# A change to a kernel

A Trainium2 kernel in raw Bass. Each change is traced through the code before it is run; then its result is given, and at the end why.

## The inputs

From the reference program:

~~~python
D_MODEL = 1024
BATCH = 1
SEQ = 128
DEPTH = 2
DEC_BATCH = 1
DEC_SEQ = 256
PAST_LEN = 128
GRID_W = 64
N_MIXERS = 2
N_HYENA_LAYERS = (DEPTH + 1) // 2
N_ATTN_LAYERS = DEPTH // 2
SHORT_CONV = 3
FILTER_HIDDEN = 64
N_BANDS = 16
POS_EMB_DIM = 1 + 2 * N_BANDS
DECAY_TARGET = 1e-2
FAST_DECAY_PCT = 0.3
SLOW_DECAY_PCT = 1.5
N_HEADS = 16
HEAD_DIM = D_MODEL // N_HEADS
WIN_ROWS = 8
WIN_COLS = 16
Q_BLOCK = 128
N_GROUPS = 4
EXPERTS_PER_GROUP = 4
N_EXPERTS = N_GROUPS * EXPERTS_PER_GROUP
TOP_K = 2
D_EXPERT = 512
DEEPNORM_ALPHA = (2 * DEPTH) ** 0.25
DEEPNORM_BETA = (8 * DEPTH) ** -0.25
LN_EPS = 1e-5
kernel_name = 'hybrid_hyena_natten_hmoe_diffusion_step'
~~~

The reference program's inputs, by name, type and shape:

~~~text
x_prompt: float32 [1, 128, 1024]
x_sample: float32 [1, 256, 1024]
cache_k: float32 [1, 1, 16, 128, 64]
cache_v: float32 [1, 1, 16, 128, 64]
c: float32 [1, 1024]
c_ctx: float32 [1024]
w_ada: float32 [2, 1024, 6144]
b_ada: float32 [2, 6144]
ln_g: float32 [2, 2, 1024]
ln_b: float32 [2, 2, 1024]
hy_w_in: float32 [1, 1024, 3072]
hy_b_in: float32 [1, 3072]
hy_conv_w: float32 [1, 3, 3072]
hy_conv_b: float32 [1, 3072]
hy_f_w1: float32 [1, 33, 64]
hy_f_b1: float32 [1, 64]
hy_f_w2: float32 [1, 64, 64]
hy_f_b2: float32 [1, 64]
hy_f_w3: float32 [1, 64, 2048]
hy_f_freq: float32 [1, 64]
hy_decay: float32 [1, 2048]
hy_d: float32 [1, 1024]
hy_w_out: float32 [1, 1024, 1024]
hy_b_out: float32 [1, 1024]
na_w_qkv: float32 [1, 1024, 3072]
na_b_qkv: float32 [1, 3072]
na_rpb: float32 [1, 16, 15, 31]
na_w_out: float32 [1, 1024, 1024]
na_b_out: float32 [1, 1024]
moe_w_group: float32 [2, 1024, 4]
moe_b_group: float32 [2, 4]
moe_w_expert: float32 [2, 1024, 16]
moe_b_expert: float32 [2, 16]
moe_w_up: float32 [2, 16, 1024, 1024]
moe_w_down: float32 [2, 16, 512, 1024]
~~~

## The kernel

This version passes the check below. Parts that the changes do not touch are left out, as marked.

~~~python
import itertools
import math
from contextlib import ExitStack
import numpy as np
import concourse.bass as bass
from concourse import mybir
D = 1024
KT = D // 128
PROMPT, SAMPLE = 128, 256
TOK = PROMPT + SAMPLE
TT = TOK // 128
COND = [0, 1, 1]
DEPTH = 2
HEADS, DH = 16, 64
PAST = 128
GRID_W, ROWS, WIN_ROWS, WIN_COLS = 64, SAMPLE // 64, 8, 16
PAIRS = HEADS // 2
# ... lines 18 to 43 left out
W_AT, W_SLOT, W_COUNT, W_PREV = {}, [], [], []
def place_weights():
    free, held, last, loads = list(range(RING)), [], {}, {}
    for name in LOAD_ORDER:
        n = PIECES.get(name, 1)
        W_AT[name] = len(W_SLOT)
# ... lines 50 to 67 left out
def ending(l):
    return [(f"out{l}_00", 1), (f"out{l}_01", 1), (f"out{l}_10", 1), (f"xf{l}_0", 2), (f"out{l}_11", 1), (f"logit{l}_0", 1), (f"tok{l}_0", 2),
            (f"out{l}_20", 1), (f"xf{l}_1", 2), (f"out{l}_21", 1), (f"logit{l}_1", 1), (f"tok{l}_1", 2),
            (f"gf{l}", 1), (f"xf{l}_2", 2), (f"logit{l}_2", 1), (f"tok{l}_2", 2), (f"rank{l}", 1)]
G_AT = {}
_at = 0
for _name, _n in [("mlp0", 1), ("decay0", 1), ("decay1", 1), ("mlp1", 1), ("decay2", 1), ("decay3", 1),
                  ("cond0", 1), ("filt0", 4), ("cond0_sum", 1), ("cond1", 1), ("filt1", 4), ("cond1_sum", 1),
                  ("cond2", 1), ("filt2", 4), ("cond2_sum", 1), ("cond3", 1), ("cond3_sum", 1), ("xm0", 8),
                  *[p for s in range(IN_W) for p in ((f"in_{s}", 4), *([(f"filtK{q}", 4) for q in range(3)] if s == 0 else []))
                    if s < 5],
# ... lines 79 to 91 stand in the diff
            shift = bank - G_AT[fixed] % 8
    return (g + shift) % 8
V_ADA, V_CC, V_CS, V_BQK = 0, 96, 104, 112
V_BIN, V_CW, V_CB = 128, 152, 224
V_LNG, V_LNB = 248, 280
V_COLS = 312
# ... lines 98 to 174 left out
def build(nc, A, y_prompt, y_sample, new_k, new_v):
# ... lines 176 to 180 left out
    with ctx:
        origin = (nc.sbuf_base + 31) // 32 * 32
        def at(name, shape, offset, dt=f32):
            return nc.alloc_sbuf_tensor_at(name, shape, dt, offset=origin + offset)
        RA = RING * 16384
        RX0 = RA + 12288 + 12384
        RTOK = RX0 + 12384
        RK = RTOK + 12288
        RM = RK + 24576
# ... lines 190 to 193 left out
        hT = at("hT", [128, KT, TOK], RA)
# ... lines 195 to 204 left out
        Y = at("Y", [128, 3, 2, D], RA)
        kT = at("kT", [128, KT, TOK], RA + 12288)
# ... lines 207 to 209 left out
        dabs = at("dabs", [128, 2 * D], RX0)
# ... lines 211 to 213 left out
        tok = at("tok", [128, TT, D], RTOK)
        fw3 = at("fw3", [128, D], RTOK)
# ... lines 216 to 228 left out
        decay = at("decay", [128, 3, 2 * D], RK)
        K = at("K", [128, 3, 2, D], RK)
        rows = at("rows", [128, 2, D], RK)
        row_beta = at("row_beta", [128, D], RA + 12288)
        rows_moe = at("rows_moe", [128, 3, D], RK + 8192)
        PT = at("PT", [128, 2, 2, 384], RK)
        bm = at("bm", [128, 3, 2, 384], RK + 6144)
        vctx = at("vctx", [128, D], RK + 15360)
# ... lines 237 to 244 stand in the diff
        Lg = at("Lg", [128, TT, 20], RM + 768)
        ohg = at("ohg", [128, TT, 4], RM + 1024)
        o1 = at("o1", [128, TT, 4], RM + 1088)
        o2 = at("o2", [128, TT, 4], RM + 1152)
# ... lines 249 to 259 left out
        order_key, order_rank, order_at, base_new = (at(n, [128, EXPERTS], RM + 3520 + 64 * i)
                                                     for i, n in enumerate(("order_key", "order_rank", "order_at", "base_new")))
# ... lines 262 to 285 left out
        ohk = at("ohk", [128, TOK], RM + 13312)
        arow_at = [at("arow0", [128, 2, 512], RS + 12288 + 4096), at("arow1", [128, 2, 512], RS + 12288)]
        ytmp = [at("tmp", [128, 2, 512], RM + 10240), at("ytmp1", [128, 2, 512], RS + 12288 + 4096)]
        tmp = ytmp[0]
# ... lines 290 to 295 stand in the diff
        first = at("first", [128, V_COLS + 136], o); o += 4 * V_COLS + 544
        VT, ident, cols = first[:, 0:V_COLS], first[:, V_COLS:V_COLS + 128], first[:, V_COLS + 128:V_COLS + 136]
        mod = [at(f"mod{l}", [128, 48, 2], o + 384 * l) for l in range(2)]; o += 768
        scond = at("scond", [128, KT, 32], o); o += 1024
# ... lines 300 to 307 left out
        ps = [ctx.enter_context(nc.psum_tensor(f"bank{i}", [128, 512], f32)) for i in range(8)]
# ... lines 309 to 312 left out
        group_ready = sem("group_ready")
        evacuated = [sem(f"evacuated{b}") for b in range(8)]
        first_in, x_in, filt_in, rows_in, rows_moe_in, moe_in, att_in, dft_in, skip_in, skip_ready = (
            sem(n) for n in ("first_in", "x_in", "filt_in", "rows_in", "rows_moe_in", "moe_in", "att_in", "dft_in", "skip_in", "skip_ready"))
        scond_ready, mod_ready, scond_zero = sem("scond_ready"), sem("mod_ready"), sem("scond_zero")
# ... lines 318 to 335 left out
        s_ready, max_ready, p_ready, rden_ready, t_ready, pv_done, o_evac, bias_in, pad_ready = (
            sem(n) for n in ("s_ready", "max_ready", "p_ready", "rden_ready", "t_ready", "pv_done", "o_evac",
                             "bias_in", "pad_ready"))
        pt_ready = [sem(f"pt_ready{i}") for i in range(2)]
        scaled = [sem(f"scaled{i}") for i in range(2)]
        bias_in = [sem(f"bias_in{i}") for i in range(3)]
        kv_out = sem("kv_out")
# ... lines 343 to 361 left out
        def w_view(i, k, n):
            return ring[W_SLOT[i]][:, :].rearrange("p (k n) -> p k n", k=k)
        def cond_rows(l):
            return ring[W_SLOT[W_AT[f"sb{l}"]]]
        def summand(q, c):
            return cond_rows(0)[:, 3 * D:4 * D] if c == 0 else w_view(W_AT["dot0_9"], 4, D)[:, q, :]
# ... lines 368 to 371 left out
        def wait_weights(eng, i):
            eng.wait_ge(w_loaded[W_SLOT[i]], 16 * W_COUNT[i])
        def wait_group(eng, g):
            eng.wait_ge(group_ready, g + 1)
        def wait_evacuated(eng, g):
            eng.wait_ge(evacuated[g % 8], g // 8 + 1)
        def wait_all_evacuated(eng, end):
            for g in range(end - 8, end):
                wait_evacuated(eng, g)
        @block.sync
        def _(sp):
            def last_group(j):
                for seg, _, _ in COND_SEG:
                    if j == W_AT[seg]:
                        return G_AT[seg]
                for l in range(DEPTH):
                    if 0 <= j - W_AT[f"out{l}"] < OUT_W:
                        return G_AT[f"out{l}_2{j - W_AT[f'out{l}']}"]
                for s in range(IN_W):
                    if j == W_AT[f"in_{s}"]:
# ... lines 392 to 398 stand in the diff
                    return
                for l in range(DEPTH):
                    m = W_AT[f"moe{l}"]
                    if m <= j < m + MOE_W:
                        sp.wait_ge(expert_done[l], (j - m) // 3 + 1)
                        return
                    if j == W_AT[f"sb{l}"]:
# ... lines 406 to 408 left out
                    for r, n in enumerate(DOTS[l]):
                        if j == W_AT[f"dot{l}_{n}"]:
# ... lines 411 to 415 left out
                sp.wait_ge(group_ready, last_group(j) + 1)
            def load(i, src, k):
                wait_slot_free(i)
                sp.dma_start(w_view(i, k, 4096 // k), src.rearrange("(k p) n -> p k n", p=128)
                             ).then_inc(w_loaded[W_SLOT[i]], 16)
            def load_biases():
                sp.wait_ge(ln_done, TT * 2)
                sp.wait_ge(rows_landed, 1)
                for m in range(2 * PAIRS):
                    if m >= 3:
                        sp.wait_ge(max_ready, 2 * (PAIRS + m - 2))
                    sp.dma_start(bm[:, m % 3, :, 0:SAMPLE], A["na_bias"][m]).then_inc(bias_in[m % 3], 16)
            def experts(l):
                up, down = A["moe_w_up"][l], A["moe_w_down"][l]
                first = W_AT[f"moe{l}"]
                def piece(i, src):
                    sp.dma_start(w_view(i, 4, 1024), src.rearrange("o (k p) n -> p (o k) n", p=128)
                                 ).then_inc(w_loaded[W_SLOT[i]], 16)
                S = moe_sems[l]
                def wait_used(i):
                    e, c = divmod(i, 3)
# ... lines 437 to 441 left out
                for i in range(MOE_W):
# ... lines 443 to 456 left out
                    elif i == RING or i == RING + 1:
                        sp.wait_ge(group_ready, G_AT[f"out{l}_21"] + 1)
                        if l == 1:
                            sp.wait_ge(kv_out, 32)
                    elif i == RING + 2:
                        sp.wait_ge(group_ready, G_AT[f"tok{l}_2"] + 2)
# ... lines 463 to 471 left out
            def rows_after_experts(l):
                sp.wait_ge(expert_done[l], EXPERTS - 1)
                for src, r in ((A["ln_g"][l, 1], 1), (A["ln_b"][l, 1], 2)):
                    sp.dma_start(rows_moe[:, r, :], bass.AP(src.tensor, src.offset, [[0, 128], [1, D]])).then_inc(rows_moe_in, 16)
# ... lines 476 to 503 left out
            sp.dma_start(dabs[0:1, :], bass.AP(A["hy_decay"].tensor, A["hy_decay"].offset, [[0, 1], [1, 2 * D]])).then_inc(dabs_in, 16)
            for d in range(2):
                sp.dma_start(fw3[d * FH:(d + 1) * FH, :], A["hy_f_w3"][0][:, d * D:(d + 1) * D]).then_inc(filt_in, 16)
# ... lines 507 to 512 left out
            for name in LOAD_ORDER[LOAD_ORDER.index("in_0"):LOAD_ORDER.index("out0")]:
                load_named(name)
                if name == "in_0":
                    sp.dma_start(dft[:], A["k_dft"]).then_inc(dft_in, 16)
                    sp.wait_ge(group_ready, G_AT["decay3"] + 1)
                    sp.dma_start(skip[0:1, :], bass.AP(A["hy_d"].tensor, A["hy_d"].offset, [[D, 1], [1, D]])).then_inc(skip_in, 16)
# ... lines 519 to 543 left out
        def _(pool):
# ... lines 545 to 584 left out
            def load_rows(l, bias):
                row_to_all(rows[:, 0, :], bias, D).then_inc(rows_in, 16)
                row_to_all(rows[:, 1, :], A["ln_g"][l, 0], D).then_inc(rows_in, 16)
            def load_beta(l):
                row_to_all(row_beta[:], A["ln_b"][l, 0], D).then_inc(rows_in, 16)
            def moe_side(l):
# ... lines 591 to 601 left out
                for t in range(TT):
                    for h in range(2):
                        wait_evacuated(pool, G_AT[f"tok{l}_{t}"] + h)
# ... lines 605 to 609 left out
                def picks_link(ins):
                    ins.then_inc(S["picks_step"], 1)
# ... lines 612 to 636 left out
                pool.wait_ge(evacuated[G_AT[f"gf{l}"] % 8], G_AT[f"gf{l}"] // 8 + 1)
# ... lines 638 to 645 left out
            pool.wait_ge(group_ready, G_AT["inv"] + KT)
# ... lines 647 to 650 left out
            pool.dma_start(kctxT[:], A["cache_kT"].rearrange("(k p) t -> p k t", p=128)).then_inc(att_in, 16)
            pool.dma_start(vctx[:].rearrange("t (h d) -> t h d", d=DH),
                           A["cache_v"][0, 0].rearrange("h t d -> t h d")).then_inc(att_in, 16)
            row_to_all(bv[:], A["na_b_qkv"][:, 2 * D:3 * D], D).then_inc(att_in, 16)
            pool.wait_ge(rows_landed, 1)
            nc.gpsimd.memset(bm[:, :, :, SAMPLE:], 0.0).then_inc(pad_ready, 1)
# ... lines 657 to 663 stand in the diff
            load_rows(1, A["na_b_out"])
            load_beta(1)
            moe_side(1)
            pool.wait_ge(rows_moe_in, 64)
# ... lines 668 to 671 left out
                pool.wait_ge(prompt_scaled, h + 1)
                nc.gpsimd.tensor_tensor(x[:, 0, hs], x[:, 0, hs], rows_moe[:, 2, hs], ALU.add).then_inc(prompt_done, 1)
        @block.tensor
        def _(pe):
# ... lines 676 to 681 stand in the diff
            def cond_rows_of(k):
                name, l, n0 = COND_SEG[k]
                i = W_AT[name]
                out = bank(G_AT[name])
                wait_weights(pe, i)
                w = w_view(i, 8, 512)
                for j in range(KT):
                    q = slice(32 * (j % 4), 32 * (j % 4) + 32)
                    last = mm(out[q, :], scond[:, j, :], w[:, j, :], j < 4, j >= 4)
                last.then_inc(group_ready, 1)
            def cond_sum_of(k):
                name, l, n0 = COND_SEG[k]
                out = bank(G_AT[f"{name}_sum"])
                wait_evacuated(pe, G_AT[name])
                for f in range(4):
                    last = mm(out[:, 2 * f:2 * f + 2], arow_at[l][:, n0 % 2, f * 128:(f + 1) * 128], cond_sum[:])
                last.then_inc(group_ready, 1)
            def gates(name, l, first_col, conds=(0, 1)):
                for c in conds:
                    for h in range(2):
                        g = G_AT[name] + 2 * (c - conds[0]) + h
                        out = bank(g)
                        for j in range(4):
                            col = mod[l][:, first_col + 4 * h + j, c:c + 1]
                            last = mm(out[:, j * 128:(j + 1) * 128], col.to_broadcast([128, 128]), ident[:])
                        last.then_inc(group_ready, 1)
            def transpose_tiles(name, src, count):
                for j in range(count):
                    out = bank(G_AT[name] + j)
                    for t in range(TT):
                        last = nc.tensor.transpose(out[:, t * 128:(t + 1) * 128], src[:, t, j * 128:(j + 1) * 128], ident[:])
                    last.then_inc(group_ready, 1)
            def turn_tile(name, src, t):
                for h in range(2):
                    out = bank(G_AT[name] + h)
                    for j in range(4):
                        last = nc.tensor.transpose(out[:, j * 128:(j + 1) * 128], src(4 * h + j, t), ident[:])
                    last.then_inc(group_ready, 1)
            def x_block(j, t):
                return x[:, t, j * 128:(j + 1) * 128]
            def to_tokens(name, src):
                for t in range(TT):
                    for h in range(2):
# ... lines 725 to 727 left out
                        last.then_inc(group_ready, 1)
            pe.wait_ge(mlp_in, 16)
            mm(bank(G_AT["mlp0"])[0:FH, 0:TOK], fw1, feat).then_inc(group_ready, 1)
            pe.wait_ge(row_ready, 1)
            pe.wait_ge(ones_ready, 1)
            def spread_decay(c):
                mm(bank(G_AT[f"decay{c}"])[:, :], ones[:], dabs[0:1, 512 * c:512 * c + 512]).then_inc(group_ready, 1)
            def filter_taps(t):
                for h in range(2):
                    for d in range(2):
                        f = slice(d * FH, (d + 1) * FH)
                        mm(bank(G_AT[f"filt{t}"] + 2 * h + d)[:, :], mh2[f, t * 128:(t + 1) * 128],
                           fw3[f, h * 512:(h + 1) * 512]).then_inc(group_ready, 1)
# ... lines 741 to 743 left out
            mm(bank(G_AT["mlp1"])[:, 0:TOK], fw2, mh1[:]).then_inc(group_ready, 1)
# ... lines 745 to 761 left out
            def spectrum_into(out, q, h, cos_src, sin_src):
                cs = slice(h * 512, (h + 1) * 512)
                for r, src in enumerate((cos_src, sin_src)):
# ... lines 765 to 770 left out
                    last.then_inc(group_ready, 1)
            pe.wait_ge(x_in, 32)
            transpose_tiles("xm0", x, KT)
            for s in range(IN_W):
                i = W_AT[f"in_{s}"]
                w = w_view(i, 8, 512)
                if s == 0:
                    pe.wait_ge(in0_half, 16)
                    for k in range(KT):
# ... lines 780 to 782 left out
                        for f in range(4):
                            last = mm(bank(G_AT["in_0"] + f)[:, 0:TOK], w[:, k, f * 128:(f + 1) * 128], hT0[:, k, :], k == 0, k == KT - 1)
                            if k == KT - 1:
                                last.then_inc(group_ready, 1)
                else:
                    wait_weights(pe, i)
                for f in range(4 if s > 0 else 0):
# ... lines 790 to 792 left out
                    last.then_inc(group_ready, 1)
                if s == 0:
# ... lines 795 to 799 left out
                    for h in range(2):
                        cs = slice(h * 512, (h + 1) * 512)
                        for r, src in enumerate((hsum, hdif)):
                            for k in range(2):
                                mm(bank(G_AT[f"filtK{1 + h}"] + 2 * r + k)[:, :], (Cs, Ss)[r][:, k, 0:128], src[:, 1 + k, cs]
                                   ).then_inc(group_ready, 1)
# ... lines 806 to 824 left out
            def sample_back(j):
# ... lines 826 to 831 left out
                last.then_inc(group_ready, 1)
# ... lines 833 to 843 left out
            pe.wait_ge(mod_ready, 2)
            gates("gm0", 0, 16)
            wait_all_evacuated(pe, G_AT["out0_00"])
            def project_out(l, src):
                def half(t, h):
# ... lines 849 to 854 left out
                    last.then_inc(group_ready, 1)
                def turn(t):
                    for h in range(2):
# ... lines 858 to 861 left out
                        last.then_inc(group_ready, 1)
                def logits(t):
# ... lines 864 to 868 left out
                    last.then_inc(group_ready, 1)
# ... lines 870 to 885 left out
                pe.wait_ge(mod_ready, (3, 5)[l])
# ... lines 887 to 892 left out
                last.then_inc(group_ready, 1)
# ... lines 894 to 896 left out
            def moe(l):
# ... lines 898 to 901 left out
                wait_evacuated(pe, G_AT[f"tok{l}_1"] + 1)
# ... lines 903 to 915 left out
                last.then_inc(group_ready, 1)
                wait_evacuated(pe, G_AT[f"logit{l}_2"])
                for h in range(2):
                    wait_evacuated(pe, G_AT[f"tok{l}_2"] + h)
# ... lines 920 to 939 left out
                def expert(e, nb, base):
# ... lines 941 to 969 left out
                    mm(ps[0][0:2, 0:2], ident[:, 0:2], ident[:, 0:2]).then_inc(expert_done[l], 1)
# ... lines 971 to 994 left out
                for h in range(2):
                    last = mm(ps[6 + h][:, :], eye_alpha[:], x[:, 2, 512 * h:512 * h + 512], True, False)
# ... lines 997 to 1017 left out
            turn_tile("xm1_0", x_block, 0)
            pe.wait_ge(norm_done, 2 * TT + 4)
            turn_tile("xm1_1", x_block, 1)
            pe.wait_ge(norm_done, 2 * TT + 6)
            turn_tile("xm1_2", x_block, 2)
# ... lines 1023 to 1025 left out
            for s in range(4):
                i = W_AT[f"qkv_{s}"]
                wait_weights(pe, i)
                w = w_view(i, 8, 512)
                for f in range(4):
                    out = bank(G_AT["qk"] + 4 * s + f)
# ... lines 1032 to 1062 stand in the diff
                    for i in range(2):
                        last = mm(S[i][:, 0:PROMPT], q[i], kT[d[i], j, 0:PROMPT])
                else:
                    for i in range(2):
                        mm(S[i][:, 0:SAMPLE], q[i], kT[d[i], j, PROMPT:TOK])
                    for i in range(2):
                        last = mm(S[i][:, SAMPLE:SAMPLE + PAST], q[i], kctxT[d[i], j, :])
                last.then_inc(s_ready, 1)
            def flip(u):
                pe.wait_ge(scaled[0], u + 1)
# ... lines 1073 to 1081 stand in the diff
            def weigh(u):
                t, j = divmod(u, PAIRS)
                quad = u // 4
# ... lines 1085 to 1091 stand in the diff
                        hs = slice((2 * j + i) * DH, (2 * j + i + 1) * DH)
# ... lines 1093 to 1104 stand in the diff
            moe(1)
        @block.scalar
        def _(act):
            act.wait_ge(first_in, 16)
# ... lines 1109 to 1111 left out
            def cond_rows_copied(k):
# ... lines 1113 to 1115 left out
                nc.scalar.activation(arow_at[l][:, n0 % 2, :], ps[bank_of(g)][:, :], ACT.Copy).then_inc(evacuated[g % 8], 1)
            def cond_sum_copied(k):
# ... lines 1118 to 1120 left out
                nc.scalar.activation(mod[l][:, 4 * n0:4 * n0 + 4, :].rearrange("p f c -> p (f c)"), ps[bank_of(g)][:, 0:8],
                                     ACT.Copy).then_inc(evacuated[g % 8], 1)
            def decays(t):
                nc.scalar.activation(decay[:, t, :], dabs[:], ACT.Exp, scale=cols[:, t:t + 1]).then_inc(decay_ready, 1)
# ... lines 1125 to 1141 left out
            def condition_rows(l):
                wait_weights(act, W_AT[f"sb{l}"])
                both = cond_rows(l)[:, 0:2 * D]
                nc.scalar.activation(both, both, ACT.Silu).then_inc(sb_ready, 1)
            def spectrum_copied(q, r, h, g):
                wait_group(act, g)
                nc.scalar.activation(K[:, q, r, h * 512:(h + 1) * 512], ps[bank_of(g)][:, :], ACT.Copy).then_inc(evacuated[g % 8], 1)
            def modulate_odd(name, l, shift, scale, dst=hT):
                for j in range(1, KT, 2):
# ... lines 1151 to 1155 left out
                    last.then_inc(evacuated[g % 8], 1)
            act.wait_ge(mod_ready, 1)
# ... lines 1158 to 1161 left out
            def middle_tap(n):
                wait_evacuated(act, G_AT[f"in_{n // 4}"] + n % 4)
                before = acc_before(n)
                if before is not None and before < 2 * KT:
                    act.wait_ge(z_used, before + 1)
                elif before is not None:
                    act.wait_ge(u_ready, before - 2 * KT + 1)
# ... lines 1169 to 1176 left out
            for n in range(24):
# ... lines 1178 to 1184 left out
                last.then_inc(evacuated[g % 8], 1)
# ... lines 1186 to 1201 left out
            for n in range(6):
                g = G_AT["ut"] + n
                wait_group(act, g)
                nc.scalar.activation(tok[:, n // 2, (n % 2) * 512:(n % 2 + 1) * 512], ps[bank_of(g)][:, :], ACT.Copy
                                     ).then_inc(evacuated[g % 8], 1)
# ... lines 1207 to 1215 left out
            def center_tile(n, t):
                act.wait_ge(mean_ready, TT * n + t + 1)
                spans = [(x[:, t, hs], hs) for hs in (slice(0, 512), slice(512, 1024))] if n % 2 == 0 else bank_spans(t)
                for i, (src, cs) in enumerate(spans):
                    ins = nc.scalar.activation(x[:, t, cs], src, ACT.Identity, bias=sd[:, 2, t:t + 1], scale=sd[:, 0, t:t + 1])
                    if len(spans) == 2 or i % 2 == 1:
                        ins.then_inc(norm_done, 1)
            def modulate_upper(name, l, shift, scale, t):
# ... lines 1224 to 1229 left out
                last.then_inc(evacuated[g % 8], 1)
            def rows_of(l, t):
                for h in range(2):
                    g = G_AT[f"tok{l}_{t}"] + h
                    wait_group(act, g)
                    nc.scalar.activation(tok[:, t, :].rearrange("a (j m p) -> a m j p", j=4, m=KT)[:, 4 * h:4 * h + 4, :, :],
                                         ps[bank_of(g)][:, :].rearrange("a (m j p) -> a m j p", m=4, j=4), ACT.Copy
                                         ).then_inc(evacuated[g % 8], 1)
            def moe(l):
# ... lines 1239 to 1248 left out
                nc.scalar.activation(gate_s[:].rearrange("p c n -> p (c n)"), ps[bank_of(g)][:, :], ACT.Copy).then_inc(evacuated[g % 8], 1)
                nc.scalar.activation(eye_alpha[:], ident[:], ACT.Copy, scale=ALPHA).then_inc(eye_ready, 1)
# ... lines 1251 to 1253 left out
                nc.scalar.activation(ex[:], ex[:], ACT.Exp).then_inc(ex_done, 1)
                act.wait_ge(spread_ready, 2 * l + 1)
                for k in range(2):
                    nc.scalar.activation(wk_all[:, k, :], ps[6 + k][:, 0:TOK], ACT.Copy).then_inc(spread_evac, 1)
# ... lines 1258 to 1260 left out
                def result(g):
                    act.wait_ge(S["y_ready"], g + 1)
                    act.wait_ge(S["yg_ready"], g * 2 + 2)
                    nc.scalar.activation(ysb[:], ps[1][:, 0:256], ACT.Copy).then_inc(S["ysb_ready"], 1)
                act.wait_ge(spread_ready, 2 * l + 2)
                for k in range(2):
                    nc.scalar.activation(pos_all[:, k, :], ps[6 + k][:, 0:TOK], ACT.Copy).then_inc(spread_evac, 1)
# ... lines 1268 to 1293 left out
                if l == 0:
                    act.wait_ge(mod_ready, 4)
                    modulate_upper("xm1_1", 1, 0, 8, 1)
                    modulate_upper("xm1_2", 1, 0, 8, 2)
                for b in range(2):
                    act.wait_ge(S[f"rows{b}_in"], ((total >> 1) + 1) * 16)
                nc.scalar.activation(sd[:, 1, 0:1], credit[:, 7:8], ACT.Copy).then_inc(rows_landed, 1)
            act.wait_ge(eps_ready, 1)
            act.wait_ge(mod_ready, 2)
            moe(0)
            condition_rows(1)
            for j in range(KT):
                g = G_AT["qk"] + KT + j
# ... lines 1307 to 1324 stand in the diff
                    m = slice(2 * u + i, 2 * u + i + 1)
                    act.wait_ge(max_ready, 2 * u + i + 1)
# ... lines 1327 to 1333 stand in the diff
                                                   scale=-1.0, accum_out=den[:, m])
                    ins.then_inc(p_ready, 1)
            def turned(u):
                n = 128 if u < PAIRS else 384
# ... lines 1338 to 1348 stand in the diff
            act.wait_ge(kv_out, 32)
        @block.vector
        def _(dve):
            v = nc.vector
            steps = [0]
            def link(ins):
                steps[0] += 1
                ins.then_inc(dve_step, 1)
# ... lines 1357 to 1361 left out
            v.tensor_reduce(cond_sum[:], ident[:].rearrange("p (j m) -> p m j", m=32)[:, 0:2, :], AX, ALU.add
# ... lines 1363 to 1378 left out
            def dot_row(l, r):
                p, q = divmod(r, 4)
                n = DOTS[l][p]
                i = W_AT[f"dot{l}_{n}"]
# ... lines 1383 to 1387 left out
                for c in range(2):
                    ins = v.tensor_tensor_reduce(scratch, w_view(i, 4, D)[:, q, :], cond_rows(l)[:, c * D:(c + 1) * D], 1.0, 0.0,
                                                 ALU.mult, ALU.add, mod[l][:, 4 * n + q, c:c + 1])
                    if q == 3 and c == 1:
                        ins.then_inc(dot_done, 1)
# ... lines 1393 to 1404 left out
            for n in range(2):
# ... lines 1406 to 1409 left out
                v.tensor_scalar(arg, ps[bank_of(g)][p, 0:TOK], fcol[p, n:n + 1], fcol[p, 2:3], ALU.add, ALU.mult
                                ).then_inc(evacuated[g % 8], 1)
# ... lines 1412 to 1417 left out
                for c in (2 * n, 2 * n + 1):
                    g = G_AT[f"decay{c}"]
                    wait_group(dve, g)
                    v.tensor_copy(dabs[:, 512 * c:512 * c + 512], ps[bank_of(g)][:, :]).then_inc(evacuated[g % 8], 1)
            for t in range(TT):
                dve.wait_ge(decay_ready, t + 1)
                for h in range(2):
# ... lines 1425 to 1429 left out
                    for d in range(2):
                        wait_group(dve, g + d)
                        v.tensor_tensor(ftmp[n % 2][:, d, :], ps[bank_of(g + d)][:, :],
                                        decay[:, t, d * D + h * 512:d * D + (h + 1) * 512], ALU.mult
                                        ).then_inc(evacuated[(g + d) % 8], 1)
# ... lines 1435 to 1441 left out
            def sample_spectrum(h):
                hs = slice(h * 512, (h + 1) * 512)
                for r in range(2):
# ... lines 1445 to 1449 left out
                    v.tensor_tensor(odd, a, b, ALU.subtract).then_inc(evacuated[g % 8], 1)
            cond_done(0, 0, 16, G_AT["cond3_sum"] + 1)
            v.memset(credit[:, 3:4], 0.0).then_inc(mod_ready, 1)
            def gates(name):
                for n in range(4):
                    g = G_AT[name] + n
                    wait_group(dve, g)
                    v.tensor_copy(gate[:, n // 2, (n % 2) * 512:(n % 2 + 1) * 512], ps[bank_of(g)][:, :]).then_inc(evacuated[g % 8], 1)
            def modulate_even(name, l, shift, scale, dst=hT):
                for j in range(0, KT, 2):
# ... lines 1460 to 1464 left out
                    last.then_inc(evacuated[g % 8], 1)
            dve.wait_ge(mod_ready, 1)
# ... lines 1467 to 1492 left out
            for n in range(6):
# ... lines 1494 to 1503 left out
                v.tensor_tensor(Y[:, q, 1, hs], uc[:, :], K[:, q, 1, hs], ALU.mult).then_inc(evacuated[gc % 8], 1)
                dve.wait_ge(evacuated[gc % 8], gc // 8 + 1)
                v.tensor_tensor(ytmp[n % 2][:, 1, :], us[:, :], K[:, q, 0, hs], ALU.mult).then_inc(evacuated[(gc + 1) % 8], 1)
# ... lines 1507 to 1520 left out
            v.memset(credit[:, 4:5], 0.0).then_inc(mod_ready, 1)
            dve.wait_ge(mod_ready, 2)
            cond_done(0, 40, 48, None)
            v.memset(credit[:, 4:5], 0.0).then_inc(mod_ready, 1)
            for j in range(KT):
# ... lines 1526 to 1528 left out
                v.tensor_tensor(yT[:, j, PROMPT:].rearrange("p (m s) -> p s m", s=2),
                                ps[bank_of(g)][:, PROMPT:TOK].rearrange("p (s m) -> p s m", s=2),
                                x0T[:, j, PROMPT + 2:PROMPT + 2 + SAMPLE].rearrange("p (m s) -> p s m", s=2), ALU.mult
                                ).then_inc(evacuated[g % 8], 1)
# ... lines 1533 to 1545 left out
            def modulate_lower(name, l, shift, scale, t, half=0):
# ... lines 1547 to 1553 left out
                last.then_inc(evacuated[g % 8], 1)
            def add_logits(l, t):
# ... lines 1556 to 1558 left out
                ins = v.tensor_tensor(Lg[:, t, :], ps[bank_of(g)][:, 0:20], br[:], ALU.add)
                ins.then_inc(evacuated[g % 8], 1)
                dve.wait_ge(evacuated[g % 8], g // 8 + 1)
            def residual(l):
# ... lines 1563 to 1573 left out
                def add_projection(t):
                    for h in range(OUT_W):
# ... lines 1576 to 1578 left out
                        v.tensor_tensor(tmp[:, h, :], ps[bank_of(g)][:, :], gate[:, COND[t], hs], ALU.mult).then_inc(evacuated[g % 8], 1)
# ... lines 1580 to 1602 left out
            def moe(l):
# ... lines 1604 to 1642 left out
                v.scalar_tensor_tensor(out=pos[:], in0=nbase[:, 16:32].unsqueeze(1).to_broadcast([128, TT, 16]),
                                       scalar=float(SLOT_TOK), in1=rk, op0=ALU.mult, op1=ALU.add).then_inc(evacuated[g % 8], 1)
# ... lines 1645 to 1654 left out
                def turned(src):
                    v.transpose(xgT[:].rearrange("p m s -> p (m s)"), src).then_inc(S["xgT_ready"], 1)
# ... lines 1657 to 1737 left out
                for t in range(TT):
                    spans = bank_spans(t)
                    for i, (src, _) in enumerate(spans):
# ... lines 1741 to 1745 left out
                if l == 0:
                    cond_done(1, 0, 16, G_AT["cond8_sum"] + 1)
                    v.memset(credit[:, 4:5], 0.0).then_inc(mod_ready, 1)
# ... lines 1749 to 1751 left out
            modulate_lower("xm1_0", 1, 0, 8, 0)
            modulate_lower("xm1_0", 1, 0, 8, 0, 1)
            modulate_lower("xm1_1", 1, 0, 8, 1)
            modulate_lower("xm1_2", 1, 0, 8, 2)
# ... lines 1756 to 1760 left out
            for j in range(KT):
                g = G_AT["qk"] + j
                wait_group(dve, g)
                v.tensor_scalar(qT[:, j, :], ps[bank_of(g)][:, 0:TOK], VT[:, V_BQK + j:V_BQK + j + 1], DH ** -0.5,
                                ALU.add, ALU.mult).then_inc(evacuated[g % 8], 1)
                for r in (2 * j, 2 * j + 1):
                    dot_row(1, r)
            for r in range(2 * KT, DOT_ROWS[1]):
                dot_row(1, r)
# ... lines 1770 to 1796 stand in the diff
                                                     ALU.add, ALU.min, m)
                    ins.then_inc(max_ready, 1)
            def reciprocals(u):
# ... lines 1800 to 1826 stand in the diff
            moe(1)
            dve.wait_ge(rows_moe_in, 64)
            for src, hs in bank_spans(2):
                link(v.scalar_tensor_tensor(out=x[:, 2, hs], in0=src, scalar=mv[:, 2, 0:1], in1=rows_moe[:, 1, hs],
# ... lines 1831 to 1847 left out
_OUTS = [("y_prompt", (1, PROMPT, D)), ("y_sample", (1, SAMPLE, D)),
         ("new_k", (1, 1, HEADS, PROMPT, DH)), ("new_v", (1, 1, HEADS, PROMPT, DH))]
def kernel(**inputs):
# ... lines 1851 to 1855 left out
    arrays["cache_kT"] = np.ascontiguousarray(arrays.pop("cache_k")[0, 0].transpose(0, 2, 1).reshape(D, PAST))
# ... lines 1857 to 1867 left out
~~~

## The check

Each version is built for the chip and then run in the instruction-level simulator with its race detector on. The run must end, and the outputs must be finite and agree with the reference within bounds. A version can fail by a data race, a semaphore race, a deadlock, NaN or inf, wrong values, a read of memory that it has not written, or a refusal by the build. The simulator fills memory that was never written with NaN and refuses most reads of bytes that still belong to an earlier tile.

## Change 1, to the kernel above

~~~diff
--- before.py
+++ after.py
@@ -79,13 +79,19 @@
                   ("cond4", 1), ("in_5", 4), ("cond4_sum", 1), ("cond5", 1),
                   ("ut", 6), ("cond5_sum", 1), ("cond6", 1), *[(f"dft{n}", 2) for n in range(6)], ("cond6_sum", 1),
                   ("inv", 8), ("gm0", 4), *ending(0),
-                  ("cond7", 1), ("cond8", 1), ("cond7_sum", 1), ("cond8_sum", 1), ("xm1_0", 2), ("xm1_1", 2), ("xm1_2", 2), ("qk", 16), ("v", 6), ("kctx", 2), ("gm1a", 2), ("gm1b", 2), *ending(1)]:
+                  ("cond7", 1), ("cond8", 1), ("cond7_sum", 1), ("cond8_sum", 1), ("xm1_0", 2), ("xm1_1", 2), ("xm1_2", 2), ("qk", 16),
+                  ("v_00", 1), ("v_10", 1), ("kctx", 2), ("v_01", 1), ("gm1a", 2), ("v_02", 1), ("v_11", 1), ("v_12", 1), ("gm1b", 2),
+                  *ending(1)]:
     G_AT[_name] = _at
     _at += _n
 APART = {G_AT[f"cond{k}{part}"]: k - 7 for k in (7, 8) for part in ("", "_sum")}
+V_ORDER = [(0, 0), (1, 0), (0, 1), (0, 2), (1, 1), (1, 2)]
+SIDE_AT, SIDE_END, SIDE_BANKS = G_AT["v_00"], G_AT["out1_00"], (2, 3, 5)
 def bank_of(g):
     if g in APART:
         return APART[g]
+    if SIDE_AT <= g < SIDE_END:
+        return SIDE_BANKS[(g - SIDE_AT) % 3]
     shift = 0
     for first, fixed, bank in (("out0_00", "xf0_2", 4), ("xm1_0", "xm1_0", 0), ("out1_00", "xf1_2", 4)):
         if g >= G_AT[first]:
@@ -237,8 +243,8 @@
         dft = at("dft", [128, DFT_COLS], RM)
         kctxT = at("kctxT", [128, KT, 128], RM)
         P = at("P", [128, 3, 2, 384], RM + 4096)
+        Pp = at("Pp", [128, 3, 2, 128], RM + 4096)
         nmax = at("nmax", [128, 48], RM + 13312)
-        bv = at("bv", [128, D], RM + 8192)
         kst = at("kst", [128, D], RK + 20480)
         wr = at("wr", [128, KT, 20], RM)
         br = at("br", [128, 20], RM + 640)
@@ -290,6 +296,7 @@
         o = RS
         x = at("x", [128, TT, D], o); o += 12288
         gate = at("gate", [128, 2, D], o)
+        bv = at("bv", [128, D], o + 4096)
         gate_s = at("gate_s", [128, 2, 256], o + 4096)
         yg = at("yg", [128, 2, 256], o + 6144)
         skip = at("skip", [128, D], o); o += 8192
@@ -392,7 +399,7 @@
                         return G_AT[f"in_{s}"] + 3
                 for s in range(QKV_W):
                     if j == W_AT[f"qkv_{s}"]:
-                        return G_AT["qk"] + 4 * s + 3 if s < 4 else G_AT["v"] + TT * (s - 4) + TT - 1
+                        return G_AT["qk"] + 4 * s + 3 if s < 4 else G_AT[f"v_{s - 4}2"]
             def wait_slot_free(i):
                 j = W_PREV[i]
                 if j is None:
@@ -657,7 +664,7 @@
             for u in range(TT * PAIRS):
                 n = 128 if u < PAIRS else 384
                 pool.wait_ge(rden_ready, u + 1)
-                p = P[:, u % 3, 0, 0:n]
+                p = Pp[:, u % 3, 0, :] if u < PAIRS else P[:, u % 3, 0, 0:n]
                 nc.gpsimd.tensor_scalar_mul(p, p, den[:, 2 * u:2 * u + 1]).then_inc(scaled[0], 1)
             pool.wait_ge(o_evac, 6)
             pool.wait_ge(kv_out, 32)
@@ -676,6 +683,12 @@
             def bank(g):
                 if g >= 8:
                     wait_evacuated(pe, g - 8)
+                if SIDE_AT + 3 <= g < SIDE_END:
+                    wait_evacuated(pe, g - 3)
+                elif SIDE_AT <= g < SIDE_END:
+                    for before in range(SIDE_AT - 8, SIDE_AT):
+                        if bank_of(before) == bank_of(g):
+                            wait_evacuated(pe, before)
                 return ps[bank_of(g)]
             def mm(out, lhsT, rhs, first=True, last=True):
                 return nc.tensor.matmul(out, lhsT, rhs, start=first, stop=last)
@@ -1032,31 +1045,26 @@
                     for k in range(KT):
                         last = mm(out[:, 0:TOK], w[:, k, f * 128:(f + 1) * 128], hT[:, k, :], k == 0, k == KT - 1)
                     last.then_inc(group_ready, 1)
-            for h in range(2):
-                i = W_AT[f"qkv_{4 + h}"]
-                wait_weights(pe, i)
-                w = w_view(i, 8, 512)
-                for t in range(TT):
-                    out = bank(G_AT["v"] + TT * h + t)
-                    for k in range(KT):
-                        last = mm(out[:, :], hT[:, k, t * 128:(t + 1) * 128], w[:, k, :], k == 0, k == KT - 1)
+            def new_keys():
+                for h in range(2):
+                    out = bank(G_AT["kctx"] + h)
+                    for j in range(4):
+                        last = nc.tensor.transpose(out[:, j * 128:(j + 1) * 128], kT[:, 4 * h + j, 0:128], ident[:])
                     last.then_inc(group_ready, 1)
-            for h in range(2):
-                out = bank(G_AT["kctx"] + h)
-                for j in range(4):
-                    last = nc.tensor.transpose(out[:, j * 128:(j + 1) * 128], kT[:, 4 * h + j, 0:128], ident[:])
-                last.then_inc(group_ready, 1)
-            pe.wait_ge(mod_ready, 5)
-            gates("gm1a", 1, 16, (0,))
-            gates("gm1b", 1, 16, (1,))
-            wait_all_evacuated(pe, G_AT["out1_00"])
-            pe.wait_ge(att_in, 48)
             units = TT * PAIRS
             def scores(u):
                 t, j = divmod(u, PAIRS)
-                if u >= 2:
-                    pe.wait_ge(p_ready if u - 2 < PAIRS else max_ready, 2 * (u - 1))
-                S = [ps[2 * (u % 2) + i] for i in range(2)]
+                if u == 0:
+                    wait_all_evacuated(pe, SIDE_AT)
+                elif u <= PAIRS:
+                    pe.wait_ge(p_ready, 2 * u)
+                elif u >= PAIRS + 2:
+                    pe.wait_ge(max_ready, 2 * (u - 1))
+                if u == PAIRS:
+                    pe.wait_ge(att_in, 48)
+                if u == PAIRS + 1:
+                    wait_all_evacuated(pe, SIDE_END)
+                S = [ps[2 * (u % 2) + i] if t > 0 else ps[i] for i in range(2)]
                 d = [slice(DH * i, DH * i + DH) for i in range(2)]
                 q = [qT[d[i], j, t * 128:(t + 1) * 128] for i in range(2)]
                 if t == 0:
@@ -1073,9 +1081,12 @@
                 pe.wait_ge(scaled[1], u + 1)
                 if u >= 1:
                     pe.wait_ge(pt_ready[0], u)
-                    pe.wait_ge(pt_ready[1], u)
+                if u > PAIRS:
+                    pe.wait_ge(pt_ready[1], u - PAIRS)
                 for i in range(2):
-                    for c in range(1 if u < PAIRS else 3):
+                    if u < PAIRS:
+                        last = nc.tensor.transpose(ps[4][:, i * 128:(i + 1) * 128], Pp[:, u % 3, i, :], ident[:])
+                    for c in range(0 if u < PAIRS else 3):
                         cs = slice(c * 128, (c + 1) * 128)
                         last = nc.tensor.transpose(ps[4 + i][:, cs], P[:, u % 3, i, cs], ident[:])
                 last.then_inc(t_ready, 1)
@@ -1085,7 +1096,10 @@
                 if u % 4 == 0 and quad >= 2:
                     pe.wait_ge(o_evac, quad - 1)
                 pe.wait_ge(pt_ready[0], u + 1)
-                pe.wait_ge(pt_ready[1], u + 1)
+                if u >= PAIRS:
+                    pe.wait_ge(pt_ready[1], u + 1 - PAIRS)
+                if t == 0:
+                    wait_evacuated(pe, G_AT[f"v_{j // 4}0"])
                 values = [tok[:, 0, :]] if t == 0 else [tok[:, 1, :], tok[:, 2, :], vctx[:, :]]
                 for c, val in enumerate(values):
                     for i in range(2):
@@ -1093,12 +1107,38 @@
                         last = mm(ps[6 + quad % 2][DH * i:DH * i + DH, (u % 4) * 128:(u % 4 + 1) * 128], val[:, hs],
                                   PT[:, u % 2, i, c * 128:(c + 1) * 128], c == 0, c == len(values) - 1)
                 last.then_inc(pv_done, 1)
-            for n in range(units + 3):
+            for s in range(len(V_ORDER) * KT):
+                h, t = V_ORDER[s // KT]
+                k = s % KT
+                n = (s - 6) // 4
+                if s == 2 * KT:
+                    new_keys()
+                if s == 3 * KT:
+                    pe.wait_ge(mod_ready, 5)
+                    gates("gm1a", 1, 16, (0,))
+                if s >= 6 and s % 4 == 2:
+                    if n < PAIRS:
+                        scores(n)
+                    if 0 <= n - 2 < PAIRS:
+                        weigh(n - 2)
+                if s >= 12 and s % 4 == 0 and n - 1 < PAIRS:
+                    flip(n - 1)
+                if s == 44:
+                    scores(PAIRS)
+                if k == 0:
+                    i = W_AT[f"qkv_{4 + h}"]
+                    out = bank(G_AT[f"v_{h}{t}"])
+                    wait_weights(pe, i)
+                last = mm(out[:, :], hT[:, k, t * 128:(t + 1) * 128], w_view(i, 8, 512)[:, k, :], k == 0, k == KT - 1)
+                if k == KT - 1:
+                    last.then_inc(group_ready, 1)
+            gates("gm1b", 1, 16, (1,))
+            for n in range(PAIRS + 1, units + 3):
                 if n < units:
                     scores(n)
-                if 0 <= n - 2 < units:
+                if PAIRS <= n - 2 < units:
                     flip(n - 2)
-                if 0 <= n - 3 < units:
+                if PAIRS <= n - 3 < units:
                     weigh(n - 3)
             pe.wait_ge(o_evac, 6)
             project_out(1, qT)
@@ -1307,18 +1347,25 @@
                 wait_group(act, g)
                 nc.scalar.activation(kT[:, j, :], ps[bank_of(g)][:, 0:TOK], ACT.Identity,
                                      bias=VT[:, V_BQK + KT + j:V_BQK + KT + j + 1]).then_inc(evacuated[g % 8], 1)
-            for g in (G_AT["v"], G_AT["v"] + TT):
-                wait_evacuated(act, g)
-            act.dma_start(new_v[0, 0].rearrange("h t d -> t h d"), tok[:, 0, :].rearrange("t (h d) -> t h d", d=DH)
-                          ).then_inc(kv_out, 16)
-            for h in range(2):
-                g = G_AT["kctx"] + h
-                wait_group(act, g)
-                nc.scalar.activation(kst[:, h * 512:(h + 1) * 512], ps[bank_of(g)][:, :], ACT.Copy).then_inc(evacuated[g % 8], 1)
-            for h in range(2):
-                wait_evacuated(act, G_AT["kctx"] + h)
-            act.dma_start(new_k[0, 0].rearrange("h t d -> t h d"), kst[:].rearrange("t (h d) -> t h d", d=DH)
-                          ).then_inc(kv_out, 16)
+            def keys_out():
+                for h in range(2):
+                    g = G_AT["kctx"] + h
+                    wait_group(act, g)
+                    nc.scalar.activation(kst[:, h * 512:(h + 1) * 512], ps[bank_of(g)][:, :], ACT.Copy).then_inc(evacuated[g % 8], 1)
+                for h in range(2):
+                    wait_evacuated(act, G_AT["kctx"] + h)
+                act.dma_start(new_k[0, 0].rearrange("h t d -> t h d"), kst[:].rearrange("t (h d) -> t h d", d=DH)
+                              ).then_inc(kv_out, 16)
+            def values_out():
+                for h in range(2):
+                    wait_evacuated(act, G_AT[f"v_{h}0"])
+                act.dma_start(new_v[0, 0].rearrange("h t d -> t h d"), tok[:, 0, :].rearrange("t (h d) -> t h d", d=DH)
+                              ).then_inc(kv_out, 16)
+            def gates_copied(name, c):
+                for h in range(2):
+                    g = G_AT[name] + h
+                    wait_group(act, g)
+                    nc.scalar.activation(gate[:, c, h * 512:(h + 1) * 512], ps[bank_of(g)][:, :], ACT.Copy).then_inc(evacuated[g % 8], 1)
             units = TT * PAIRS
             def exponentials(u):
                 for i in range(2):
@@ -1327,7 +1374,7 @@
                     if u < PAIRS:
                         if u >= 3 and i == 0:
                             act.wait_ge(t_ready, u - 2)
-                        ins = nc.scalar.activation(P[:, u % 3, i, 0:128], ps[2 * (u % 2) + i][:, 0:128], ACT.Exp,
+                        ins = nc.scalar.activation(Pp[:, u % 3, i, :], ps[i][:, 0:128], ACT.Exp,
                                                    bias=nmax[:, m], accum_out=den[:, m])
                     else:
                         ins = nc.scalar.activation(P[:, u % 3, i, :], P[:, u % 3, i, :], ACT.Exp, bias=nmax[:, m],
@@ -1338,11 +1385,27 @@
                 act.wait_ge(t_ready, u + 1)
                 if u >= 2:
                     act.wait_ge(pv_done, u - 1)
-                nc.scalar.activation(PT[:, u % 2, 0, 0:n], ps[4][:, 0:n], ACT.Copy).then_inc(pt_ready[0], 1)
-            for n in range(units + 2):
+                if u < PAIRS:
+                    nc.scalar.activation(PT[:, u % 2, :, 0:128], ps[4][:, 0:256].rearrange("p (i n) -> p i n", i=2), ACT.Copy
+                                         ).then_inc(pt_ready[0], 1)
+                else:
+                    nc.scalar.activation(PT[:, u % 2, 0, :], ps[4][:, 0:384], ACT.Copy).then_inc(pt_ready[0], 1)
+            for n in range(PAIRS + 1):
+                if n == 3:
+                    keys_out()
+                if n == 4:
+                    values_out()
+                if n == 5:
+                    gates_copied("gm1a", 0)
+                exponentials(n)
+                if n >= 1:
+                    turned(n - 1)
+            wait_evacuated(act, G_AT["v_12"])
+            gates_copied("gm1b", 1)
+            for n in range(PAIRS + 1, units + 2):
                 if n < units:
                     exponentials(n)
-                if n >= 2:
+                if n - 2 >= PAIRS:
                     turned(n - 2)
             act.wait_ge(mod_ready, 5)
             moe(1)
@@ -1770,27 +1833,22 @@
             cond_done(1, 16, 48, None)
             v.memset(credit[:, 4:5], 0.0).then_inc(mod_ready, 1)
             dve.wait_ge(att_in, 48)
-            for n in range(6):
-                g = G_AT["v"] + n
-                h, t = divmod(n, TT)
+            def values(n):
+                h, t = V_ORDER[n]
+                g = G_AT[f"v_{h}{t}"]
                 hs = slice(h * 512, (h + 1) * 512)
                 wait_group(dve, g)
                 v.tensor_tensor(tok[:, t, hs], ps[bank_of(g)][:, :], bv[:, hs], ALU.add).then_inc(evacuated[g % 8], 1)
-            for c, name in enumerate(("gm1a", "gm1b")):
-                for h in range(2):
-                    g = G_AT[name] + h
-                    wait_group(dve, g)
-                    v.tensor_copy(gate[:, c, h * 512:(h + 1) * 512], ps[bank_of(g)][:, :]).then_inc(evacuated[g % 8], 1)
             units = TT * PAIRS
             def maximum(u):
                 dve.wait_ge(s_ready, u + 1)
                 for i in range(2):
-                    S, m = ps[2 * (u % 2) + i], nmax[:, 2 * u + i:2 * u + i + 1]
+                    S, m = ps[2 * (u % 2) + i] if u >= PAIRS else ps[i], nmax[:, 2 * u + i:2 * u + i + 1]
                     if u < PAIRS:
                         ins = v.reduce_max(m, S[:, 0:PROMPT], AX, negate=True)
                     else:
                         if i == 0:
-                            dve.wait_ge(t_ready, u - 2)
+                            dve.wait_ge(t_ready, max(PAIRS, u - 2))
                             dve.wait_ge(bias_in[(u - PAIRS) % 3], 16 * ((u - PAIRS) // 3 + 1))
                             dve.wait_ge(pad_ready, 1)
                         ins = v.tensor_tensor_reduce(P[:, u % 3, i, :], S[:, 0:384], bm[:, (u - PAIRS) % 3, i, :], -1.0, 3.0e38,
@@ -1800,27 +1858,38 @@
                 dve.wait_ge(p_ready, 2 * u + 2)
                 v.reciprocal(den[:, 2 * u:2 * u + 2], den[:, 2 * u:2 * u + 2]).then_inc(rden_ready, 1)
                 dve.wait_ge(rden_ready, u + 1)
-                p = P[:, u % 3, 1, 0:128 if u < PAIRS else 384]
+                p = Pp[:, u % 3, 1, :] if u < PAIRS else P[:, u % 3, 1, :]
                 v.tensor_scalar_mul(p, p, den[:, 2 * u + 1:2 * u + 2]).then_inc(scaled[1], 1)
             def turned(u):
                 n = 128 if u < PAIRS else 384
                 dve.wait_ge(t_ready, u + 1)
                 if u >= 2:
                     dve.wait_ge(pv_done, u - 1)
-                v.tensor_copy(PT[:, u % 2, 1, 0:n], ps[5][:, 0:n]).then_inc(pt_ready[1], 1)
+                v.tensor_copy(PT[:, u % 2, 1, :], ps[5][:, 0:384]).then_inc(pt_ready[1], 1)
             def heads_out(w):
                 t, half = divmod(w, 2)
                 dve.wait_ge(pv_done, 4 * w + 4)
                 v.tensor_copy(qT[:, 4 * half:4 * half + 4, t * 128:(t + 1) * 128],
                               ps[6 + w % 2][:, :].rearrange("p (j n) -> p j n", j=4)).then_inc(o_evac, 1)
-            for n in range(units + 4):
+            for n in range(11):
+                if n < PAIRS:
+                    maximum(n)
+                    reciprocals(n)
+                if n == 10:
+                    maximum(PAIRS)
+                if n % 2 == 0:
+                    values(n // 2)
+                if n == 5 or n == 9:
+                    heads_out(n // 4 - 1)
+            reciprocals(PAIRS)
+            for n in range(PAIRS + 1, units + 4):
                 if n < units:
                     maximum(n)
-                if 0 <= n - 1 < units:
+                if PAIRS < n - 1 < units:
                     reciprocals(n - 1)
-                if 0 <= n - 2 < units:
+                if PAIRS <= n - 2 < units:
                     turned(n - 2)
-                if n >= 4 and n % 4 == 3:
+                if n >= 12 and n % 4 == 3:
                     heads_out(n // 4 - 1)
             dve.wait_ge(o_evac, 6)
             residual(1)
~~~

### Trace

1. Hunks in order.
- Group table: `("v", 6)` becomes six one-group names interleaved with kctx, gm1a and gm1b. `V_ORDER`, `SIDE_AT` and `SIDE_END` are new, and `SIDE_BANKS` is (2, 3, 5).
- Tiles: `Pp` [128,3,2,128] is added at RM+4096. `bv` moves from RM+8192 to `o + 4096`, the bytes of `gate[:, 1]`, `gate_s` and `yg`.
- Sync: the last group of qkv_4 and qkv_5 becomes `v_02` and `v_12`.
- Pool: scales `Pp` for u < 8.
- Tensor: `bank` gets side waits. Prompt scores use ps[0] and ps[1], prompt flips use ps[4]. The v matmuls run in 48 steps with attention units placed between them.
- Scalar: keys, values and gate copies become functions. `turned` copies both halves for u < 8. The loop is split at `PAIRS`.
- Vector: `values(n)`, maxima and `heads_out` are interleaved in `range(11)`. The gate copies leave this engine.

2. Group numbers. Let S = SIDE_AT. Then v_00 is S, v_10 S+1, kctx S+2 and S+3, v_01 S+4, gm1a S+5 and S+6, v_02 S+7, v_11 S+8, v_12 S+9, gm1b S+10 and S+11; out1_00 stays 12 above S. Does PE signal in that order? v_00 ends at s=7 and v_10 at 15. `new_keys()` runs at s=16, v_01 ends at 23, gm1a runs at 24, then v_02 ends at 31, v_11 at 39, v_12 at 47, and gm1b follows. The count in `group_ready` matches. The qkv slots are released at the true last readers, v_02 and v_12.

3. Side banks. S takes bank 2, S+1 bank 3, S+2 bank 5, and so on cyclically. `wait_evacuated(pe, g - 3)` covers reuse, and for the first three the loop over `range(SIDE_AT - 8, SIDE_AT)` finds the qk group in that bank. Prompt units use 0, 1, 4, 6 and 7. `scores(0)` waits for all eight last qk groups before touching any of them. `scores(9)` moves to banks 2 and 3 behind `wait_all_evacuated(pe, SIDE_END)`, and flip(8) into bank 5 comes later still.

4. `Pp` occupies 3*2*128*4 = 3072 bytes, RM+4096 to RM+7168, exactly slot 0 of `P`. Unit 9 writes that slot; it waits `max(PAIRS, u - 2)` = 8 on `t_ready`, so all prompt transposes have read `Pp`. Unit 8 writes slot 2, elsewhere. Closed by that wait.

5. `bv` against the gate bytes. Could gm1b overwrite `bv` before its last read? `gates_copied("gm1b", 1)` follows `wait_evacuated(act, G_AT["v_12"])`, and v_12 is the last `values`. The earlier side, where the DMA lands on `gate_s` and `yg` of the first MoE, depends on the waits in left-out lines 647 to 650; that part stays undecided here.

6. Now the queues, by hand. A unit on PE: scores at s%4==2 with n=(s-6)//4, `weigh(n - 2)` in the same step, `flip(n - 1)` at s%4==0.
- s=6: scores(0). s=10: scores(1), needing `p_ready` 2, given by exponentials(0).
- s=12: n=1, flip(0), needing both `scaled` at 1. Vector n=0 runs maximum(0), reciprocals(0), values(0); v_00 was signalled at s=7.
- s=14: scores(2) needs `p_ready` 4. weigh(0) needs `pt_ready[0]` 1. Scalar n=1 runs exponentials(1), then turned(0), which needs flip(0) from s=12. This proceeds.

7. Middle trip. At s=24 gm1a needs S+2 and S+3 evacuated, done by `keys_out()` at Scalar n=3. Next is flip(3), then `bank` for v_02 waits for S+4, which is values(2) at Vector n=4. That follows maximum(4) and reciprocals(4), whose scores(4) ran at s=22 and whose exponentials(4) need no later PE work. At s=26 weigh(3) raises `pv_done` to 4, which frees heads_out(0) at Vector n=5. This proceeds too.

8. Last trips of the prompt part. PE: s=34 gives n=7, scores(7) and weigh(5). s=36 is flip(6), s=38 weigh(6), s=40 flip(7). At s=42, n=9, so `weigh(n - 2)` is weigh(7). Only at s=44 comes `scores(PAIRS)`, unit 8.
What does weigh(7) need? `pe.wait_ge(pt_ready[0], u + 1)`, that is 8. The only increments for prompt units are in Scalar's `turned`, one per unit, so the eighth is turned(7).

9. Where is turned(7) on Scalar? The loop is `for n in range(PAIRS + 1)`, with `exponentials(n)` and then `turned(n - 1)`. At n=8 it issues exponentials(8) first, then turned(7). Exponentials(8) opens with `act.wait_ge(max_ready, 2 * u + i + 1)` = 17, before the `u < PAIRS` branch. `max_ready` reaches 16 with unit 7; the 17th increment is maximum(8).

10. Can maximum(8) run first? It begins with `dve.wait_ge(s_ready, u + 1)` = 9, and the ninth `s_ready` is scores(8), at PE s=44, behind weigh(7). The cycle is: weigh(7) waits for turned(7); turned(7) stands behind exponentials(8); exponentials(8) waits for maximum(8); maximum(8) waits for scores(8); scores(8) stands behind weigh(7).
A second cycle agrees. Vector n=9 calls heads_out(1), which waits `pv_done` 8 from weigh(7), and maximum(8) comes only at n=10.

11. Could any queue slip past? The Trainium skill's TensorE page says only LDWEIGHTS is pulled ahead and MATMULs stay in program order. It gives ScalarE and VectorE strict FIFO queues. A wait at the head therefore holds what follows. Is there slack from unit 8 being counted differently? scores increments `s_ready` once per unit, and unit 8 is not issued earlier: the s%4==2 branch has `if n < PAIRS`. No slack.

12. Remaining places. In the sample loop flip(8) to flip(23), `pt_ready[1]` restarts at u - PAIRS, matching Vector's `turned` beginning at unit 8. Pool scaling from SBUF to SBUF is legal, and the activation reading ps[4] as [128,2,128] stays inside one bank. No earlier certain fault appears.

13. Weighing. The undecided bytes under `bv` are only a possibility in unseen lines. The loop of waits at unit 7 and unit 8 is fixed by program order on PE and Scalar and holds on every schedule. The forecast is that the run stops with PE at weigh(7), Scalar at exponentials(8) and Vector at heads_out(1).

Verdict before the run: it deadlocks (chance of passing: 2 in 100).

### Result

The version deadlocked.

~~~text
DeadlockException: Deadlock detected!
simulate(): machine quiescent with 22 timeline(s) still parked — deadlock:
  core 0 I-1714: parked on SemWait { wait: SyncWait { sync_type: semaphore, id: 176, ant_name: Some("rden_ready"), wait_mode: sem_ge_imm, wait_value: Some(9), wait_reg: None }, receive_overhead_ns: 35 }
  core 0 I-4942: parked on SemWait { wait: SyncWait { sync_type: semaphore, id: 182, ant_name: Some("pt_ready0"), wait_mode: sem_ge_imm, wait_value: Some(8), wait_reg: None }, receive_overhead_ns: 12 }
  core 0 I-7895: parked on SemWait { wait: SyncWait { sync_type: semaphore, id: 174, ant_name: Some("max_ready"), wait_mode: sem_ge_imm, wait_value: Some(17), wait_reg: None }, receive_overhead_ns: 8 }
[cut]
~~~

## Why change 1 failed

Another version passed the same check. Against the failing version:

~~~diff
--- before.py
+++ after.py
@@ -1397,9 +1397,11 @@
                     values_out()
                 if n == 5:
                     gates_copied("gm1a", 0)
-                exponentials(n)
+                if n < PAIRS:
+                    exponentials(n)
                 if n >= 1:
                     turned(n - 1)
+            exponentials(PAIRS)
             wait_evacuated(act, G_AT["v_12"])
             gates_copied("gm1b", 1)
             for n in range(PAIRS + 1, units + 2):
~~~

The message parks I-4942 on `pt_ready0` at 8 and I-7895 on `max_ready` at 17. The first is likely `weigh(7)`, with `pe.wait_ge(pt_ready[0], u + 1)`; the second is `exponentials(8)`, with `2 * u + i + 1`. `rden_ready` at 9 is likely the Pool scaling of unit 8, a victim.

On Scalar, trip n=8 of `range(PAIRS + 1)` issues `exponentials(n)` before `turned(n - 1)`. The eighth `pt_ready[0]` comes from `turned(7)`, queued behind `exponentials(8)`. That needs `maximum(8)`, which needs the ninth `s_ready` from `scores(PAIRS)` at s=44, behind `weigh(7)` at s=42. Vector also reaches `heads_out(1)`, waiting for `pv_done` 8, before `maximum(8)`.

The old loop issued `scores(n)` before `weigh(n - 3)`, and that order protected it: `scores(8)` preceded `weigh(5)`.

The repair guards the call with `if n < PAIRS:` and puts `exponentials(PAIRS)` after the loop. `turned(7)` then comes first, freeing `weigh(7)`, `heads_out(1)` and `scores(8)`: a cure.

The deciding rule comes from the code's program order plus the Trainium skill's TensorE page: MATMULs keep program order, and ScalarE and VectorE queues are strict FIFO. A chip would hang too (not run).

The trace in hindsight. The forecast was right. Steps 8 to 10 decided it, and the recount holds: `weigh(7)` at s=42, `scores(PAIRS)` at s=44, `pt_ready[0]` at 8, `max_ready` at 17, `s_ready` at 9. The second cycle of step 10 passes through the same Scalar order, so moving `exponentials(8)` opens both.

Step 5 rested on left-out lines for the load of `bv` over `gate_s` and `yg`. The deadlock does not settle it; the other version keeps that placement and passes, so the check found no race there. Step 13's place for Vector, `heads_out(1)`, is likely; the cut message does not print it.

To carry over. When a pipelined loop is split and one engine's issue order shifts, walk the last unit of the first part on each engine: a wait for the next unit must not stand ahead of the increment that the current unit still owes when what it waits for is queued behind a wait for that increment.
